# A change to a kernel

A Trainium2 kernel in raw Bass. Each change is traced through the code before it is run; then its result is given, and at the end why.

## The inputs

From the reference program:

~~~python
D_MODEL = 1024
BATCH = 1
SEQ = 256
DEPTH = 1
BRANCH_W = D_MODEL // 2
POOL_WINDOWS = (2, 4, 8, 16)
N_POOL_GROUPS = len(POOL_WINDOWS)
POOL_GROUP_W = BRANCH_W // N_POOL_GROUPS
DILATED_GROUPS = ((128, 1), (512, 4), (2048, 16))
N_ATT_GROUPS = len(DILATED_GROUPS)
HEAD_DIM = 64
HEADS_PER_GROUP = BRANCH_W // HEAD_DIM
N_ATT_HEADS = N_ATT_GROUPS * HEADS_PER_GROUP
QKV_W = N_ATT_HEADS * HEAD_DIM
Q_BLOCK = 128
NUM_BUCKETS = 32
MAX_DISTANCE = 1024
IN_W = 2 * BRANCH_W + 3 * QKV_W + BRANCH_W + 2 * D_MODEL
RMS_EPS = 1e-6
NEG_INF = -1e30
DEPTH_2 = 2
N_MIXERS = 2
N_CONV_LAYERS = (DEPTH_2 + N_MIXERS - 1) // N_MIXERS
N_ATTN_LAYERS = DEPTH_2 // N_MIXERS
CONV_WIDTH = 3
N_HEADS = 16
N_KV_HEADS = 4
HEAD_DIM_2 = D_MODEL // N_HEADS
GROUP = N_HEADS // N_KV_HEADS
WINDOW = 128
BLOCK = 128
NEG_INF_2 = -1e30
N_BUCKETS = 32
MAX_DISTANCE_2 = 128
PEER_HEADS = 8
N_KEYS = 128
N_EXPERTS = N_KEYS * N_KEYS
PEER_TOPK = 16
QUERY_DIM = 256
SUB_DIM = QUERY_DIM // 2
def setup_inputs(seed=0):
    out = dict(first_inputs(seed))
    for name, value in second_inputs(seed + 1).items():
        if name != "x":
            out[name + "_2"] = value
    return out
def setup_inputs(seed=0):
    import zlib
    import numpy as np
    out = dict(_drawn_inputs(seed))
    spreads = {}
    factors = {'b_gate': 8.0,
     'attn_norm_g_2': 8.0,
     'attn_sink_2': 8.0,
     'rel_bias_2': 8.0,
     'ffn_norm_g_2': 8.0,
     'peer_w_q_2': 3.716,
     'peer_subkeys_2': 3.732,
     'peer_u_2': 4.127,
     'peer_v_2': 3.7,
     'final_norm_g_2': 2.873}
    for name, (base, spread) in spreads.items():
        noise = np.random.default_rng([zlib.crc32(name.encode()), seed]).standard_normal(out[name].shape)
        drawn = base * np.exp(spread * noise) if base else spread * noise
        out[name] = __import__('jax').numpy.asarray(drawn.astype(out[name].dtype))
    for name, factor in factors.items():
        out[name] = (out[name] * factor).astype(out[name].dtype)
    return out
~~~

## The kernel

This version passes the check below. Parts that the changes do not touch are left out, as marked.

~~~python
from contextlib import ExitStack
import numpy as np
import concourse.bass as bass
from concourse import mybir
F32 = mybir.dt.float32
U32 = mybir.dt.uint32
ALU = mybir.AluOpType
ACT = mybir.ActivationFunctionType
AX_X = mybir.AxisListType.X
P = 128
SEQ = 256
D = 1024
TILES = SEQ // P
KC = D // P
# ... lines 15 to 17 left out
LOWEST = -3e38
UP = 2.0 ** 26
GUESS = float(0x5f3759df + 2 ** 30)
NEWTON = (3.0, 12.0, 768.0)
# ... lines 22 to 26 left out
HD = 64
POOL_GROUPS = 4
REL = 512
CLASSES = 4
CLASS = SEQ // CLASSES
# ... lines 32 to 37 left out
PEER_HEADS = 8
NKEYS = 128
TOPK = 16
EXPERTS = NKEYS * NKEYS
UNITS = PEER_HEADS * TILES
# ... lines 43 to 48 stand in the diff
PF_FFN = 68
PF_ALL = 84
C_ID, C_INV, C_IOTA = 0, 128, 1152
# ... lines 52 to 67 stand in the diff
SCORES_OUT_AT = {at_groups[-1] + 3: part for part, at_groups in PART_SLOTS.items()}
RESIDUAL_AT, ROOT_AT, SCALED_AT, TURN_AT, TURNED_ACT_AT, TURNED_DVE_AT = 29, 31, 33, 36, 37, 37
TURN2_AT, TURNED2_AT, KV2_AT, KV2_OUT_AT, Q2_AT, Q2_OUT_AT = 83, 85, (86, 87, 89, 90), 92, ((94, 96, 98, 100), (103, 105, 107)), 101
NORMS = [(0, 0), (0, 1), (1, 0), (2, 0), (1, 1), (2, 1), (3, 0), (3, 1), (4, 0), (4, 1), (5, 0), (5, 1), (6, 0), (6, 1)]
def landed_value(b, use):
    return 16 * sum(FILLS[b][:use + 1])
# ... lines 74 to 82 stand in the diff
def step(norm, tile):
    return NORMS.index((norm, tile)) + 1
# ... lines 85 to 89 left out
def bucket_table():
# ... lines 91 to 93 left out
    for n, (window, dil) in enumerate(GROUPS):
        apart = CLASSES * ((CLASS - 1) - np.arange(2 * CLASS)) if n else rel
# ... lines 96 to 103 left out
        half = 1 << g
        count = np.minimum(pos + half - 1, SEQ - 1) - np.maximum(pos - half, 0) + 1
# ... lines 106 to 108 left out
def build(nc, A, out):
    with ExitStack() as ctx:
        def sb(name, shape, dt=F32):
            return ctx.enter_context(nc.sbuf_tensor(name, shape, dt))
        def sem(name):
            return ctx.enter_context(nc.semaphore(name))
        bias_rows1 = nc.dram_tensor("bias_rows1", [HEADS1, ROWS1], F32)
        bias_rows2 = nc.dram_tensor("bias_rows2", [HEADS2, REL], F32)
        ps = [ctx.enter_context(nc.psum_tensor(f"ps{i}", [P, 1024], F32)) for i in range(4)]
        psA, psB, psC, psD = ps
        wbuf = sb("wbuf", [P, 3, KC, 512])
        x = sb("x", [P, TILES, D])
        xn = sb("xn", [P, TILES, D])
        hT = sb("hT", [P, KC, SEQ])
        gain_row = sb("gain_row", [P, D])
        pf = sb("pf", [P, PF_ALL])
        const = sb("const", [P, C_ALL])
# ... lines 126 to 130 left out
        rinv = sb("rinv", [P, TILES])
        small = sb("small", [P, 64])
# ... lines 133 to 135 left out
        iota16 = const[:, C_IOTA:C_IOTA + TOPK]
        def at(first, *shape):
            n = int(np.prod(shape))
            v = arena[:, first:first + n]
            if len(shape) == 2:
                v = v.rearrange("p (a b) -> p a b", a=shape[0])
            elif len(shape) == 3:
                v = v.rearrange("p (a b c) -> p a b c", a=shape[0], b=shape[1])
            return v
# ... lines 145 to 157 left out
        raw = at(23568, KC, SEQ)
# ... lines 159 to 175 left out
        ybT = at(26880, 4, SEQ)
        prod_a = at(0, 4 * SEQ)
# ... lines 178 to 184 stand in the diff
        gate_c1 = at(26880, 4, P)
# ... lines 186 to 192 stand in the diff
        cand = at(24736, TOPK * TOPK)
        onehot = at(24992, 2, TOPK, TOPK)
        gate_diag = at(24992, SINGLES * GROUP, P)
        top_v = at(25504, 2, TOPK)
        top_i = at(25536, 2, TOPK).bitcast(U32)
        sel_v = at(25568, TOPK)
# ... lines 199 to 204 stand in the diff
        gate = at(25712, 2, TOPK)
        dot = at(25744, 2, TOPK)
        act_e = at(25776, 2, TOPK)
        coef = at(25808, 2, TOPK)
        SUBK = 30080
        subk = at(SUBK, 16, NKEYS)
# ... lines 211 to 251 left out
        tile_turned = sem("tile_turned")
        tile_turned_act = sem("tile_turned_act")
        tile_turned_dve = sem("tile_turned_dve")
        dve_step = sem("dve_step")
# ... lines 256 to 277 left out
        conv_done = sem("conv_done")
        late_landed = [sem(f"late_landed{i}") for i in range(3)]
        near_done = sem("near_done")
        late_done = sem("late_done")
# ... lines 282 to 295 left out
        out2_done = sem("out2_done")
        queries_done = sem("queries_done")
# ... lines 298 to 303 stand in the diff
        expert_ready = sem("expert_ready")
        gate_ready = sem("gate_ready")
        landed = [sem(f"landed{e}") for e in range(RING)]
# ... lines 307 to 311 left out
        ring_free = sem("ring_free")
# ... lines 313 to 319 left out
        def cols(w, first, n):
            return w.rearrange("(k p) c -> p k c", p=P)[:, :, first:first + n]
        TURNED_TO = ((psA, psB), (psC, psD), (psD, psB), (psC, psD), (psA, psB))
        def bank1(u):
            return ps[2 + u // 2][:, (u % 2) * 512:(u % 2 + 1) * 512]
# ... lines 325 to 339 stand in the diff
            return (psB[:, 0:512], psC[:, 512:1024], psB[:, 512:1024])[i].rearrange("p (m t) -> p m t", m=4)
        def tile_columns(n, t):
# ... lines 342 to 344 left out
        def _(sp):
            sp.dma_start(x[:, 0], A["x"][0, 0:P]).then_inc(x_loaded[0], 16)
            sp.dma_start(const[:, C_ID:C_ID + P], A["const"][:, C_ID:C_ID + P]).then_inc(ident_loaded, 16)
            sp.dma_start(x[:, 1], A["x"][0, P:2 * P]).then_inc(x_loaded[1], 16)
            sp.dma_start(pf[:], A["pf"]).then_inc(param_loaded, 16)
            def load_heads(i, b, first):
                sp.wait_ge(chunk_done[b], ONE + i)
                for g in range(NG):
                    at_col = i * P + first + g * 512
                    to = first_landed[g] if i == 0 and b == 0 else w_landed[b]
# ... lines 355 to 374 left out
            for j in range(2):
# ... lines 376 to 378 left out
                sp.dma_start(wbuf[:, 2, 0:4], cols(A["w_proj_a"][0], j * 512, 512)).then_inc(w_landed[2], 16)
                sp.dma_start(wbuf[:, 2, 4:8], cols(A["w_proj_b"][0], j * 512, 512)).then_inc(w_landed[2], 16)
            load(0, 7, cols(A["w_out"][0], 0, 512))
# ... lines 382 to 395 stand in the diff
            for c in (2, 3):
                load(*QUERY_FILLS[0][c], cols(A["peer_w_q_2"][0], c * 512, 512))
# ... lines 398 to 401 left out
            sp.wait_ge(landed[place(UNITS - 1, TOPK - 1)], arrival(UNITS - 1, TOPK - 1))
            for c in range(2):
                sp.wait_ge(ring_free, RING + UNITS * TOPK - (2, 0)[c])
# ... lines 405 to 428 left out
        def _(pool):
# ... lines 430 to 445 left out
            for r in range(2):
                half = slice(r * CLASS, (r + 1) * CLASS)
# ... lines 448 to 452 left out
            pool.dma_start(wpool, A["w_pool"][0].rearrange("g c d -> c g d")).then_inc(wpool_loaded, 16)
            pool.wait_ge(pooled_done, 1)
            nc.gpsimd.memset(cu[:], 0.0).then_inc(pads_zero, 1)
            def gathers(layer):
                if layer:
                    pool.wait_ge(x_added, 7)
                for unit in range(UNITS * layer, UNITS * (layer + 1)):
                    pool.wait_ge(expert_ready, unit + layer + (1 if unit == UNITS * layer else 2))
# ... lines 461 to 480 stand in the diff
        @block.scalar
        def _(act):
            def norm(k, t):
                nc.scalar.activation(xn[:, t], x[:, t], ACT.Square, accum_out=sumsq[:, t:t + 1]).then_inc(sumsq_done, 1)
            def norm_in_halves(layer):
                act.wait_ge(x_half, layer + 1)
                nc.scalar.activation(xn[:, 1, 0:512], x[:, 1, 0:512], ACT.Square, accum_out=small[:, 56:57]).then_inc(sumsq_half, 1)
                if layer == 0:
                    act.wait_ge(half_turned, 1)
                    for c in range(4):
                        last = nc.scalar.activation(hT[:, c, P:SEQ], tile_columns(3, 1)[:, c], ACT.Copy,
                                                    scale=pf[:, PF_ATT + c:PF_ATT + c + 1])
# ... lines 493 to 544 left out
            for j in range(2):
                act.wait_ge(merged_done, j) if j else act.wait_ge(gates_done, 2)
                for n, (b, src, dst) in ((1, (1, psB, sig_b)), (0, (0, psA, sig_a))):
                    act.wait_ge(chunk_done[b], ONE + 6 + j)
                    for m in range(4):
                        bias = pf[:, PF_BG + 8 * n + 4 * j + m:PF_BG + 8 * n + 4 * j + m + 1]
# ... lines 551 to 560 left out
            nc.scalar.activation(gate_c, psB[:].rearrange("p (m t) -> p m t", m=4), ACT.Copy).then_inc(gc_copied, 1)
            act.wait_ge(near_done, 1)
            act.wait_ge(conv_done, 1)
# ... lines 564 to 570 stand in the diff
                act.wait_ge(queries_done, q + 1)
                if q > 1:
                    act.wait_ge(keys_done, q - 1)
                nc.scalar.activation(turned, products, ACT.Copy).then_inc(pq_copied, 1)
            def scores_out(layer, part):
# ... lines 576 to 582 stand in the diff
                    nc.scalar.activation(kept, keyed, ACT.Copy).then_inc(scores_ready, 1)
            def keys_out(t):
                to = slice(t * P, (t + 1) * P)
                act.wait_ge(kv2_done, 2 * t + 1)
                nc.scalar.activation(kT2[:, :, to], psA[:, 0:2 * P].rearrange("p (c t) -> p c t", c=2), ACT.Copy).then_inc(k2_copied, 1)
            def values_out(t):
                act.wait_ge(kv2_done, 2 * t + 2)
                if t == 0:
                    nc.scalar.activation(v2[:, t], psA[:, 512:768], ACT.Copy).then_inc(v2_copied, 1)
# ... lines 592 to 594 left out
            def peer(layer):
                base = UNITS * layer
# ... lines 597 to 616 left out
                def mix_single(unit, e):
# ... lines 618 to 622 left out
                    act.wait_ge(ring_free, unit * TOPK + e + 1)
                    nc.scalar.activation(diag[:, place(unit, e)], gate_diag[:, e - (TOPK - SINGLES * GROUP)], ACT.Copy, scale=act_e[:, b, e:e + 1])\
# ... lines 625 to 630 stand in the diff
                        for e in range(g * GROUP, (g + 1) * GROUP):
                            mix_single(base + v, e)
# ... lines 633 to 653 left out
                if layer == 0:
                    nc.scalar.activation(small[:, 60:61], ident[:, 0:1], ACT.Exp)
# ... lines 656 to 668 stand in the diff
                    act.wait_ge(probT2_done, n + 1)
                    if n > 1:
                        act.wait_ge(av2_done, n - 1)
                    nc.scalar.activation(probT2[:, n % 2], psD[:, 0:512], ACT.Copy).then_inc(probT2_copied, 1)
                def exp(n, a):
                    at_col = 2 * (n % 4) + a
                    act.wait_ge(max2_done, 2 * n + a + 1)
                    nc.scalar.activation(prob2[:, n % 3, a], prob2[:, n % 3, a], ACT.Exp, scale=-1.0,
                                         bias=small[:, 16 + at_col:17 + at_col],
                                         accum_out=small[:, 24 + at_col:25 + at_col]).then_inc(exp2_done, 1)
# ... lines 679 to 688 left out
            def last_heads_out():
                for n in range(8 * TILES - LAST_HEADS, 8 * TILES):
                    act.wait_ge(av2_done, n + 1)
                    nc.scalar.activation(hT[:, n % 8, P:2 * P], psD[:, 512:512 + P][:, ::-1], ACT.Copy).then_inc(att2_copied, 1)
            attend(0)
# ... lines 694 to 702 stand in the diff
            peer(1)
        @block.tensor
        def _(pe):
            mm = nc.tensor.matmul
            def turn(n, t, src, first=0):
                for c in range(first, KC):
                    last = nc.tensor.transpose(tile_columns(n, t)[:, c], src[:, t, c * P:(c + 1) * P], ident)
                last.then_inc(tile_turned, 1)
# ... lines 711 to 906 left out
            conv_columns(0, psA, 1, range(4)).then_inc(chunk_done[0], 1)
# ... lines 908 to 923 stand in the diff
            near(0, psD, NEAR)
            pe.wait_ge(conv_done, 1)
            near(1, psC, NEAR)
# ... lines 927 to 967 stand in the diff
                    last = mm(psA[:, c * P:(c + 1) * P], wbuf[:, b, k, c * P:(c + 1) * P], hT[:, k, t * P:(t + 1) * P],
# ... lines 969 to 977 left out
            def tile_queries(dst, t, c, j, first=0, end=KC):
                b, use = Q_FILLS[c]
                pe.wait_ge(w_landed[b], landed_value(b, use))
                for k in range(first, end):
                    last = mm(dst[:, j * P:(j + 1) * P], wbuf[:, b, k, j * P:(j + 1) * P], hT[:, k, t * P:(t + 1) * P], start=(k == 0), stop=(k == KC - 1))
                if j == 3 and end == KC:
                    last.then_inc(q2_done, 1)
# ... lines 985 to 1040 left out
            def peer(layer):
                base = UNITS * layer
                def weighted(unit, t, g):
                    n = unit * UNIT_GROUPS + g
                    for e in range(g * GROUP, (g + 1) * GROUP):
# ... lines 1046 to 1053 left out
                        last.then_inc(ring_free, 1)
                for n in range(UNITS * UNIT_GROUPS):
# ... lines 1056 to 1064 stand in the diff
                        if n == OUT_SLOTS[0]:
                            pe.wait_ge(conv_done, 3)
# ... lines 1067 to 1082 left out
                    if layer == 0:
# ... lines 1084 to 1092 left out
                        if n in KV2_AT[2:]:
                            h = KV2_AT[2:].index(n)
                            tile_values(0, h * KC // 2, (h + 1) * KC // 2)
# ... lines 1096 to 1105 stand in the diff
            pe.wait_ge(x_added, 3)
# ... lines 1107 to 1121 stand in the diff
            turn_first_half()
            tile_queries(psC[:, 512:1024], 0, 1, 3, 0, 4)
# ... lines 1124 to 1139 left out
            tile_queries(psD[:, 0:512], 1, 0, 0, 0, 5)
            pe.wait_ge(x_added, 7)
# ... lines 1142 to 1156 stand in the diff
            pe.wait_ge(att2_copied, 16)
            pe.wait_ge(scores_ready, NPARTS + 2)
            peer(1)
        @block.vector
        def _(dve):
            class Chain:
                first, n = 0, 0
                def link(self, ins):
                    self.n += 1
                    ins.then_inc(dve_step, 1)
                    dve.wait_ge(dve_step, self.first + self.n)
                def loop(self, i, per):
                    self.before, self.first, self.n, self.per = self.first + self.n, i * per + (self.first + self.n), 0, per
                def end(self, times):
# ... lines 1171 to 1207 left out
            def norm(k, t, gains, dst, halves=None):
                root_of(k, t, halves)
                scaled(t, gains, dst, halves)
# ... lines 1211 to 1369 left out
            def conv_late():
                dve.wait_ge(gc_copied, 3)
                dve.wait_ge(late_done, 2)
                link(nc.vector.tensor_tensor(cu[:, :, 1 + P:1 + SEQ], late_columns(1), gate_c1, ALU.mult))
                taps(1, cu[:, :, P:SEQ + 2], cacc1, P)
                dve.wait_ge(late_done, 3)
                nc.vector.tensor_tensor(cT[:, 4:8, P:SEQ], late_columns(2), cacc1, ALU.mult).then_inc(conv_done, 1)
            def peer(layer, attend=None):
                def apart():
                    dve.sem_inc(dve_waited, 1)
                def linked(ins):
                    link(ins)
                    apart()
                def topk_grid():
# ... lines 1384 to 1411 stand in the diff
                    link(nc.vector.tensor_scalar(sel_j, sel_p, 15, None, ALU.bitwise_and))
                    for p, sel in enumerate((sel_i, sel_j)):
                        last = nc.vector.tensor_tensor(onehot[:, p], sel.unsqueeze(2).to_broadcast([P, TOPK, TOPK]),
                                                       iota16.unsqueeze(1).to_broadcast([P, TOPK, TOPK]), ALU.is_equal)
                    link(last)
# ... lines 1417 to 1426 stand in the diff
                def largest(values, indices, srcs, r):
                    eight = slice(8 * r, 8 * r + 8)
                    for value, src in zip(values, srcs):
                        last = nc.vector.max(value[:, eight], src)
                    linked(last)
                    for value, index, src in zip(values, indices, srcs):
                        last = nc.vector.max_index(index[:, eight], value[:, eight], src)
                    linked(last)
# ... lines 1435 to 1443 left out
                def select(v, piece):
                    values, indices, srcs = key_views(v)
                    if piece == 0:
                        scores_of(v)
                        largest(values, indices, srcs, 0)
                    if piece == 1:
                        without_largest(values, srcs)
                    if piece == 2:
                        largest(values, indices, srcs, 1)
                    if piece == 3:
                        topk_grid()
                    if piece == 4:
                        largest([sel_v], [sel_p], [cand], 0)
# ... lines 1457 to 1463 stand in the diff
                        spread_keys()
                    if piece == 8:
                        topk_experts(v)
                def gates(v):
                    unit = base + v
# ... lines 1469 to 1474 stand in the diff
                        dve.wait_ge(landed[place(unit, e)], arrival(unit, e))
                        last = nc.vector.tensor_tensor_reduce(out=ring[:, place(unit, e), 0:D], in0=xn[:, v // PEER_HEADS],
                                                              in1=ring[:, place(unit, e), 0:D], scale=1.0, scalar=0.0,
                                                              op0=ALU.mult, op1=ALU.add,
# ... lines 1479 to 1521 stand in the diff
                        gates(v + 1)
# ... lines 1523 to 1608 left out
def kernel(**inputs):
    import concourse.bacc as bacc
    from concourse.bass_utils import run_bass_kernel_spmd
    def raw(name):
        return np.ascontiguousarray(inputs[name])
    def feature_columns(v):
        return np.ascontiguousarray(np.reshape(v, (-1, P)).T)
# ... lines 1616 to 1622 stand in the diff
    arrays["attn_w_o_2"] = np.ascontiguousarray(wo.reshape(2, 2, 4, HD, D).transpose(0, 2, 1, 3, 4).reshape(D, D))
# ... lines 1624 to 1635 left out
~~~

## The check

Each version is built for the chip and then run in the instruction-level simulator with its race detector on. The run must end, and the outputs must be finite and agree with the reference within bounds. A version can fail by a data race, a semaphore race, a deadlock, NaN or inf, wrong values, a read of memory that it has not written, or a refusal by the build. The simulator fills memory that was never written with NaN and refuses most reads of bytes that still belong to an earlier tile.

## Change 1, to the kernel above

~~~diff
--- before.py
+++ after.py
@@ -43,6 +43,7 @@
 GROUP = 2
 LAST_HEADS = 2
 RING = 9
+RING_ORDERS = ((0, 1, 7, 2, 3, 4, 5, 6, 8), tuple(range(RING)))
 UNIT_GROUPS = TOPK // GROUP
 SINGLES = 2
 PF_NORM, PF_CONV, PF_ATT, PF_POOL, PF_BG, PF_CW = 0, 8, 16, 24, 28, 44
@@ -52,16 +53,15 @@
 C_ALL = 1168
 FILLS = ([0] + [3] * 3 + [1] * 9, [3] * 4 + [1] * 9, [3] * 4 + [1] + [2] * 2 + [1] * 5)
 QUERY_FILLS = ((None, (0, 9), (1, 10), (2, 9)), ((1, 12), (2, 11), (0, 12)))
-FREED_BY = {(0, 9): ("queries", 7), (1, 10): ("queries", 8), (2, 9): ("queries", 9),
+FREED_BY = {(0, 9): ("queries", 12), (1, 10): ("queries", 14), (2, 9): ("queries", 16),
             (0, 10): ("q2", 3), (2, 10): ("q2", 4), (1, 11): ("kv2", 4)}
 KV_FILL, Q_FILLS, OUT_FILL = (1, 11), ((0, 10), (2, 10)), (0, 11)
 MIXER_FILLS = (((0, 7), (1, 7)), ((1, 9), (2, 8)))
 NEAR = P + 1
-PARTS = ((0, 0), (0, 0), (1, 0), (2, 0), (3, 0), (0, 1), (1, 1), (2, 1), (3, 1))
-NPARTS = len(PARTS)
-PART_SLOTS = {2: (1, 2, 4, 5), 3: (17, 18, 19, 20), 4: (27, 29, 31, 33), 5: (42, 44, 46, 48), 6: (52, 54, 56, 58),
-              7: (62, 64, 66, 68), 8: (71, 73, 75, 77)}
-OUT_SLOTS = (6, 7, 9, 10, 12, 13, 14, 16)
+NPARTS = UNITS
+PART_SLOTS = {2: (1, 3), 3: (11, 12), 4: (18, 20), 5: (22, 24), 6: (27, 29), 7: (32, 34), 8: (42, 44), 9: (46, 48),
+              10: (52, 54), 11: (56, 58), 12: (62, 64), 13: (66, 68), 14: (71, 73), 15: (75, 77)}
+OUT_SLOTS = (4, 6, 7, 9, 10, 13, 15, 16)
 QUERY_AT = {n: (part, m) for part, at_groups in PART_SLOTS.items() for m, n in enumerate(at_groups)}
 QUERIES_OUT_AT = {at_groups[-1] + 1: part for part, at_groups in PART_SLOTS.items()}
 KEYS_AT = {at_groups[-1] + 2: part for part, at_groups in PART_SLOTS.items()}
@@ -74,9 +74,10 @@
 def done_value(b, use):
     return sum(1 for u in range(use + 1) if (b, u) not in FREED_BY)
 def place(unit, e):
-    return (unit % UNITS * TOPK + e) % RING
+    return RING_ORDERS[unit // UNITS][(unit % UNITS * TOPK + e) % RING]
 def arrival(unit, e):
-    earlier = (UNITS * TOPK - place(unit, e) + RING - 1) // RING if unit >= UNITS else 0
+    turn = RING_ORDERS[0].index(place(unit, e))
+    earlier = (UNITS * TOPK - turn + RING - 1) // RING if unit >= UNITS else 0
     return 16 * (earlier + (unit % UNITS * TOPK + e) // RING + 1)
 def pair_value(layer, n, i=0):
     return layer * (UNITS * UNIT_GROUPS + SINGLES) + n + max(0, n - (UNITS * UNIT_GROUPS - SINGLES)) + i + 1
@@ -178,7 +179,9 @@
         prod_b = at(1024, 4 * SEQ)
         merged = at(2048, KC, SEQ)
         wpool = at(4096, 4, P)
-        late_w = [at(4112 + 4096 * i, KC, 512) for i in range(3)]
+        late_w = [at(4112 + 4096 * i, (KC, KC, KC // 2)[i], 512) for i in range(3)]
+        spare = const[:, C_INV:C_INV + 1024].rearrange("p (k c) -> p k c", k=2)
+        spare2 = xn[:, 1].rearrange("p (k c) -> p k c", k=2)
         gate_c = at(16400, 4, SEQ)
         cu = at(17424, 4, SEQ + 2)
         cacc = at(24992, 4, SEQ)
@@ -186,7 +189,7 @@
         cacc1 = at(27392, 4, P)
         cT = at(27904, KC, SEQ)
         ring = at(16, RING, 2 * D)
-        pqT = at(18464, 2, 4, P)
+        pqT = at(18464, 2, 2, P)
         diag = at(19488, RING, P)
         w4 = at(20640, KC, 512)
         scores = at(25856, TILES, 2 * PEER_HEADS, NKEYS)
@@ -199,6 +202,7 @@
         sel_p = at(25584, TOPK).bitcast(U32)
         sel_i = at(25600, TOPK).bitcast(U32)
         sel_j = at(25616, TOPK).bitcast(U32)
+        sel_ij = at(25600, 2, TOPK).bitcast(U32)
         key_ij = at(25632, 2, TOPK)
         expert = at(25664, 2, TOPK).bitcast(U32)
         gate_e = at(25696, TOPK)
@@ -298,6 +302,10 @@
         pq_copied = sem("pq_copied")
         mixer_out = sem("mixer_out")
         keys_done = sem("keys_done")
+        first_queries_done = sem("first_queries_done")
+        first_queries_copied = sem("first_queries_copied")
+        first_keys_done = sem("first_keys_done")
+        first_lists_read = sem("first_lists_read")
         scores_ready = sem("scores_ready")
         topk_done = sem("topk_done")
         gate_exp = sem("gate_exp")
@@ -325,15 +333,22 @@
         def bank2(n, a):
             return (psB, psC)[n % 2][:, a * 512:(a + 1) * 512]
         def part_views(layer, part):
-            c, t = PARTS[part]
-            half = slice(2 * part, 2 * part + 2) if part < 2 else slice(0, 4)
-            buf = 0 if part < 2 else (part - 1) % 2
-            if part < 2 and layer:
-                products, keyed = psA[:, 0:512], psA[:, 512:1024]
+            h, t = part % PEER_HEADS, part // PEER_HEADS
+            buf = (part - 1) % 2
+            if part == 1 and layer:
+                products, keyed = psA[:, 256:512], psA[:, 768:1024]
             else:
-                products, keyed = psC[:, buf * 512:(buf + 1) * 512], psD[:, buf * 512:(buf + 1) * 512]
-            return (products.rearrange("p (m t) -> p m t", m=4)[:, half], pqT[:, buf, half],
-                    keyed.rearrange("p (m n) -> p m n", m=4)[:, half], scores[:, t, 4 * c + half.start:4 * c + half.stop])
+                products, keyed = psC[:, buf * 512:buf * 512 + 256], psD[:, buf * 512:buf * 512 + 256]
+            return (products.rearrange("p (m t) -> p m t", m=2), pqT[:, buf],
+                    keyed.rearrange("p (m n) -> p m n", m=2), scores[:, t, 2 * h:2 * h + 2])
+        def first_views(layer):
+            held, first = ((psD, 0), (psB, 384))[layer]
+            return ([psA[:, m * 512:m * 512 + P] for m in range(2)], pqT[:, 1],
+                    held[:].rearrange("p (a c) -> p a c", a=2)[:, :, first:first + P])
+        def late_row(i, k):
+            if i < 2 or k < 4:
+                return late_w[i][:, k]
+            return spare[:, k - 4] if k < 6 else spare2[:, k - 6]
         def near_columns(src, n):
             return src[:].rearrange("p (m t) -> p m t", m=4)[:, :, 0:n]
         def late_columns(i):
@@ -382,14 +397,19 @@
             load(1, 7, cols(A["w_out"][0], 512, 512))
             load(2, 7, cols(A["conv_w_in_2"][0], 2 * D, 512))
             sp.wait_ge(mixed_done, 1)
-            for i, first in enumerate((D, 2 * D, 0)):
+            for i, first in enumerate((D, 2 * D)):
                 sp.dma_start(late_w[i], cols(A["conv_w_in_2"][0], first + 512, 512)).then_inc(late_landed[i], 16)
+            last_late = cols(A["conv_w_in_2"][0], 512, 512)
+            sp.dma_start(late_w[2], last_late[:, 0:4]).then_inc(late_landed[2], 16)
+            sp.dma_start(spare, last_late[:, 4:6]).then_inc(late_landed[2], 16)
             load(0, 8, cols(A["conv_w_in_2"][0], 0, 512))
             load(1, 8, cols(A["conv_w_in_2"][0], D, 512))
             sp.wait_ge(xn_done, step(1, 1))
             sp.dma_start(subk, A["subk"][0].rearrange("p (c n) -> p c n", c=16)).then_inc(subk_loaded, 16)
             sp.dma_start(gain_row[:], A["ffn_norm_g_2"][0].partition_broadcast(P)).then_inc(gain_loaded, 16)
             sp.dma_start(w4, cols(A["peer_w_q_2"][0], 0, 512)).then_inc(w4_landed, 16)
+            sp.wait_ge(tile_turned, 4)
+            sp.dma_start(spare2, last_late[:, 6:8]).then_inc(late_landed[2], 16)
             load(1, 9, cols(A["conv_w_out_2"][0], 0, 512))
             load(2, 8, cols(A["conv_w_out_2"][0], 512, 512))
             load(*QUERY_FILLS[0][1], cols(A["peer_w_q_2"][0], 512, 512))
@@ -461,20 +481,20 @@
                     for g in range(UNIT_GROUPS):
                         if unit == UNITS * layer and g == UNIT_GROUPS // 2:
                             pool.wait_ge(expert_ready, unit + layer + 2)
-                        if unit == 0 and 0 < g < 4:
-                            pool.wait_ge(late_done, g)
-                        if unit == 0 and g == 4:
-                            pool.wait_ge(conv_done, 3)
                         for e in range(g * GROUP, (g + 1) * GROUP):
+                            if unit == 0 and e in (3, 5, 7):
+                                pool.wait_ge(late_done, e // 2)
+                            if unit == 0 and e == 8:
+                                pool.wait_ge(conv_done, 3)
                             if unit == UNITS and e == RING - 2:
                                 pool.wait_ge(max2_done, 2 * HEADS2)
                             pool.wait_ge(ring_free, unit * TOPK + e + 1)
                             pool.sem_inc(pool_waited, 1)
-                            pool.indirect_dma_start(ring[:, place(unit, e)], None, A["peer_uv"],
+                            pool.indirect_dma_start(ring[:, place(unit, e)], None, A[f"peer_uv{layer}"],
                                                     bass.IndirectOffsetOnAxis(ap=expert[:, unit % 2, e:e + 1], axis=0))\
                                 .then_inc(landed[place(unit, e)], 16)
             gathers(0)
-            pool.wait_ge(ring_free, RING + UNITS * TOPK - 6)
+            pool.wait_ge(ring_free, RING + UNITS * TOPK - 5)
             pool.wait_ge(landed[place(UNITS - 1, TOPK - 2)], arrival(UNITS - 1, TOPK - 2))
             pool.dma_start(bias2[0][:, :, 0:SEQ], bass.AP(bias_rows2, P, [[1, P], [REL, HEADS2], [1, SEQ]])).then_inc(bias2_loaded[0], 16)
             gathers(1)
@@ -564,7 +584,22 @@
             nc.scalar.activation(gate_c[:, :, 0:NEAR], near_columns(psD, NEAR), ACT.Copy).then_inc(gc_copied, 1)
             def softmax_exp(unit):
                 act.wait_ge(topk_done, unit + (ONE + 1))
-                nc.scalar.activation(gate_e, sel_v, ACT.Exp, bias=small[:, 8:9], accum_out=small[:, 9:10]).then_inc(gate_exp, 1)
+                scale = 1.0 if unit % UNITS else rinv[:, 0:1]
+                nc.scalar.activation(gate_e, sel_v, ACT.Exp, bias=small[:, 8:9], scale=scale,
+                                     accum_out=small[:, 9:10]).then_inc(gate_exp, 1)
+            def first_queries_out(layer):
+                q = NPARTS * layer
+                products, turned, _ = first_views(layer)
+                act.wait_ge(first_queries_done, layer + 1)
+                if q:
+                    act.wait_ge(keys_done, q - 1)
+                nc.scalar.activation(turned[:, 0], products[0], ACT.Copy).then_inc(first_queries_copied, 1)
+                act.wait_ge(queries_done, q + 1)
+                nc.scalar.activation(turned[:, 1], products[1], ACT.Copy).then_inc(pq_copied, 1)
+            def first_scores_out(layer):
+                _, _, keyed = first_views(layer)
+                act.wait_ge(first_lists_read, layer + 1)
+                nc.scalar.activation(scores[:, 0, 0:2], keyed, ACT.Copy).then_inc(scores_ready, 1)
             def queries_out(layer, part):
                 q = NPARTS * layer + part
                 products, turned, _, _ = part_views(layer, part)
@@ -576,7 +611,7 @@
                 q = NPARTS * layer + part
                 _, _, keyed, kept = part_views(layer, part)
                 act.wait_ge(keys_done, q + 1)
-                if PARTS[part][1] == 0:
+                if part < PEER_HEADS:
                     act.wait_ge(xn_done, step(3 + 2 * layer, 0))
                     nc.scalar.activation(kept, keyed, ACT.Copy, scale=rinv[:, 0:1]).then_inc(scores_ready, 1)
                 else:
@@ -625,6 +660,9 @@
                         .then_inc(diag_done, 1)
                 for n in range(UNITS * UNIT_GROUPS):
                     v, g = n // UNIT_GROUPS, n % UNIT_GROUPS
+                    if layer == 0 and n == 2:
+                        queries_out(0, 1)
+                        scores_out(0, 1)
                     if n < UNITS * UNIT_GROUPS - SINGLES:
                         mix(base + v, g)
                     else:
@@ -656,13 +694,11 @@
             act.wait_ge(x_added, 3)
             turned_out(2, 0, PF_FFN)
             norm(3, 0)
-            queries_out(0, 0)
-            scores_out(0, 0)
+            first_queries_out(0)
+            first_scores_out(0)
             act.wait_ge(late_done, 1)
             nc.scalar.activation(gate_c1, late_columns(0), ACT.Copy).then_inc(gc_copied, 1)
             softmax_exp(0)
-            queries_out(0, 1)
-            scores_out(0, 1)
             peer(0)
             def attend(t):
                 def copy_probs(n):
@@ -694,9 +730,10 @@
             act.wait_ge(x_added, 7)
             turned_out(4, 0, PF_FFN + KC)
             norm(5, 0)
-            for part in range(2):
-                queries_out(1, part)
-                scores_out(1, part)
+            first_queries_out(1)
+            first_scores_out(1)
+            queries_out(1, 1)
+            scores_out(1, 1)
             softmax_exp(UNITS)
             attend(1)
             last_heads_out()
@@ -908,16 +945,16 @@
             conv_columns(1, psB, 1, range(4)).then_inc(chunk_done[1], 1)
             columns(psC, 2, 7)
             def near(i, dst, n):
-                pe.wait_ge(late_landed[i], 16)
+                pe.wait_ge(late_landed[i], (16, 16, 48)[i])
                 for m in range(4):
                     for k in range(KC):
-                        last = mm(dst[:, m * SEQ:m * SEQ + n], late_w[i][:, k, m * P:(m + 1) * P], hT[:, k, 0:n],
+                        last = mm(dst[:, m * SEQ:m * SEQ + n], late_row(i, k)[:, m * P:(m + 1) * P], hT[:, k, 0:n],
                                   start=(k == 0), stop=(k == KC - 1))
                 last.then_inc(near_done, 1)
             def late(i, ms, ks=range(KC)):
                 for m in ms:
                     for k in ks:
-                        last = mm(late_columns(i)[:, m], late_w[i][:, k, m * P:(m + 1) * P], hT[:, k, P:SEQ],
+                        last = mm(late_columns(i)[:, m], late_row(i, k)[:, m * P:(m + 1) * P], hT[:, k, P:SEQ],
                                   start=(k == 0), stop=(k == KC - 1))
                 if m == 3:
                     last.then_inc(late_done, 1)
@@ -927,41 +964,51 @@
             pe.wait_ge(gc_copied, 1)
             near(2, psB, P)
             def query_weights(layer, part):
-                c = PARTS[part][0]
+                c = part % PEER_HEADS // 2
                 if c == (0, 3)[layer]:
                     pe.wait_ge(w4_landed, (16, 48)[layer])
                     return w4
                 b, use = QUERY_FILLS[layer][c]
                 pe.wait_ge(w_landed[b], landed_value(b, use))
                 return wbuf[:, b]
+            def query_product(to, layer, part, m, first=0, end=KC):
+                t, col = part // PEER_HEADS, (2 * (part % 2) + m) * P
+                w = query_weights(layer, part)
+                for k in range(first, end):
+                    last = mm(to, w[:, k, col:col + P], hT[:, k, t * P:(t + 1) * P], start=(k == 0), stop=(k == KC - 1))
+                return last
             def queries(layer, part, m):
-                c, t = PARTS[part]
                 q = NPARTS * layer + part
-                w = query_weights(layer, part)
                 products, _, _, _ = part_views(layer, part)
-                first, count = (2 * part, 2) if part < 2 else (0, 4)
-                if m == first and q > 1:
+                if m == 0 and q > 1:
                     pe.wait_ge(pq_copied, q - 1)
-                if m == first and q == 2:
+                if m == 0 and q == 2:
                     pe.wait_ge(conv_done, 3)
-                for k in range(KC):
-                    last = mm(products[:, m - first], w[:, k, m * P:(m + 1) * P], hT[:, k, t * P:(t + 1) * P],
-                              start=(k == 0), stop=(k == KC - 1))
-                return last, m == first + count - 1
+                last = query_product(products[:, m], layer, part, m)
+                if m == 1:
+                    last.then_inc(queries_done, 1)
             def keys(layer, part):
-                c, t = PARTS[part]
                 q = NPARTS * layer + part
                 _, turned, keyed, _ = part_views(layer, part)
-                first, count = (2 * part, 2) if part < 2 else (0, 4)
                 pe.wait_ge(pq_copied, q + 1)
-                if q > 1:
-                    pe.wait_ge(scores_ready, q if part == 1 else q - 1)
-                elif q:
-                    pe.wait_ge(scores_ready, q)
+                pe.wait_ge(scores_ready, q if part == 1 else q - 1)
+                if part == 1:
+                    pe.wait_ge(expert_ready, q + layer)
+                for m in range(2):
+                    last = mm(keyed[:, m], turned[:, m], subk[:, 2 * (part % PEER_HEADS) + m], start=True, stop=True)
+                last.then_inc(keys_done, 1)
+            def first_head(layer, between):
+                q = NPARTS * layer
+                products, turned, keyed = first_views(layer)
+                query_product(products[0], layer, 0, 0).then_inc(first_queries_done, 1)
+                query_product(products[1], layer, 0, 1, 0, 5)
+                pe.wait_ge(first_queries_copied, layer + 1)
                 pe.wait_ge(subk_loaded, 16 * (layer + 1))
-                for m in range(count):
-                    last = mm(keyed[:, m], turned[:, m], subk[:, 4 * c + first + m], start=True, stop=True)
-                last.then_inc(keys_done, 1)
+                mm(keyed[:, 0], turned[:, 0], subk[:, 0], start=True, stop=True).then_inc(first_keys_done, 1)
+                query_product(products[1], layer, 0, 1, 5, KC).then_inc(queries_done, 1)
+                between()
+                pe.wait_ge(pq_copied, q + 1)
+                mm(keyed[:, 1], turned[:, 1], subk[:, 1], start=True, stop=True).then_inc(keys_done, 1)
             def tile_keys(t, c, first=0, end=KC):
                 b = KV_FILL[0]
                 for k in range(first, end):
@@ -1056,9 +1103,9 @@
                     v, g = n // UNIT_GROUPS, n % UNIT_GROUPS
                     weighted(base + v, v // PEER_HEADS, g)
                     if n in QUERY_AT:
-                        if QUERY_AT[n] == (5, 0):
+                        if QUERY_AT[n] == (PEER_HEADS, 0):
                             turned_in((2, 4)[layer], 1)
-                        query_part(layer, *QUERY_AT[n])
+                        queries(layer, *QUERY_AT[n])
                     if n in KEYS_AT:
                         keys(layer, KEYS_AT[n])
                     if layer == 0 and n in OUT_SLOTS:
@@ -1096,10 +1143,6 @@
                         for c in range(2):
                             if n in Q2_AT[c]:
                                 tile_queries(psC[:, c * 512:(c + 1) * 512], 0, c, Q2_AT[c].index(n))
-            def query_part(layer, part, m):
-                last, ends = queries(layer, part, m)
-                if ends:
-                    last.then_inc(queries_done, 1)
             mixer(1, 0, 0, cT, conv_done)
             mixer(1, 0, 1, cT, conv_done)
             late(0, range(1))
@@ -1107,15 +1150,12 @@
             turn(2, 0, x)
             late(0, range(1, 2), range(0, 5))
             turned_in(2, 0)
-            query_part(0, 0, 0)
-            query_part(0, 0, 1)
-            keys(0, 0)
-            late(0, range(1, 2), range(5, KC))
+            first_head(0, lambda: late(0, range(1, 2), range(5, KC)))
             late(0, range(2, 4))
             late(1, range(4))
             late(2, range(4))
-            query_part(0, 1, 2)
-            query_part(0, 1, 3)
+            queries(0, 1, 0)
+            queries(0, 1, 1)
             keys(0, 1)
             peer(0)
             pe.wait_ge(x_half, 1)
@@ -1142,15 +1182,14 @@
             turn(4, 0, x)
             tile_queries(psD[:, 0:512], 1, 0, 0, 5, KC)
             turned_in(4, 0)
-            query_part(1, 0, 0)
-            query_part(1, 0, 1)
-            keys(1, 0)
-            for j in range(1, 4):
+            first_head(1, lambda: tile_queries(psD[:, 0:512], 1, 0, 1, 0, 3))
+            tile_queries(psD[:, 0:512], 1, 0, 1, 3, KC)
+            for j in range(2, 4):
                 tile_queries(psD[:, 0:512], 1, 0, j)
             for j in range(4):
                 tile_queries(psD[:, 512:1024], 1, 1, j)
-            query_part(1, 1, 2)
-            query_part(1, 1, 3)
+            queries(1, 1, 0)
+            queries(1, 1, 1)
             keys(1, 1)
             pe.wait_ge(q2_copied, 4)
             attend(1)
@@ -1384,28 +1423,36 @@
                     grid = cand.rearrange("p (a b) -> p a b", a=TOPK)
                     linked(nc.vector.tensor_tensor(grid, top_v[:, 0].unsqueeze(2).to_broadcast([P, TOPK, TOPK]),
                                                  top_v[:, 1].unsqueeze(1).to_broadcast([P, TOPK, TOPK]), ALU.add))
-                def first_experts(r):
-                    half, sel = slice(8 * r, 8 * r + 8), (sel_i, sel_j)
-                    if r:
-                        linked(nc.vector.match_replace(cand, sel_v[:, 0:8], cand, LOWEST))
-                    linked(nc.vector.max(sel_v[:, half], cand))
-                    linked(nc.vector.max_index(sel_p[:, half], sel_v[:, half], cand))
-                    nc.vector.tensor_scalar(sel_i[:, half], sel_p[:, half], 4, None, ALU.logical_shift_right)
-                    link(nc.vector.tensor_scalar(sel_j[:, half], sel_p[:, half], 15, None, ALU.bitwise_and))
-                    for p in range(2):
-                        last = nc.vector.tensor_tensor(onehot[:, p, half], sel[p][:, half].unsqueeze(2).to_broadcast([P, 8, TOPK]),
-                                                       iota16.unsqueeze(1).to_broadcast([P, 8, TOPK]), ALU.is_equal)
-                    link(last)
-                    for p in range(2):
-                        last = nc.vector.tensor_tensor(onehot[:, p, half], onehot[:, p, half],
-                                                       top_i[:, p].unsqueeze(1).to_broadcast([P, 8, TOPK]), ALU.mult)
-                    link(last)
-                    for p in range(2):
-                        last = nc.vector.tensor_reduce(key_ij[:, p, half], onehot[:, p, half], AX_X, ALU.add)
-                    link(last)
-                    link(nc.vector.tensor_scalar(key_ij[:, 0, half], key_ij[:, 0, half], float(NKEYS), float(EXPERTS * layer), ALU.mult, ALU.add))
-                    nc.vector.tensor_tensor(expert[:, 0, half], key_ij[:, 0, half], key_ij[:, 1, half], ALU.add).then_inc(expert_ready, 1)
+                def first_lists():
+                    _, _, keyed = first_views(layer)
+                    for m, (arrived, count) in enumerate(((first_keys_done, layer + 1), (keys_done, NPARTS * layer + 1))):
+                        dve.wait_ge(arrived, count)
+                        apart()
+                        linked(nc.vector.max(top_v[:, m, 0:8], keyed[:, m]))
+                        linked(nc.vector.max_index(top_i[:, m, 0:8], top_v[:, m, 0:8], keyed[:, m]))
+                    dve.sem_inc(first_lists_read, 1)
+                def first_grid():
+                    grid = cand[:, 0:64].rearrange("p (a b) -> p a b", a=8)
+                    linked(nc.vector.tensor_tensor(grid, top_v[:, 0, 0:8].unsqueeze(2).to_broadcast([P, 8, 8]),
+                                                   top_v[:, 1, 0:8].unsqueeze(1).to_broadcast([P, 8, 8]), ALU.add))
+                def chosen(r, src, wide, shift):
+                    half = slice(8 * r, 8 * r + 8)
+                    picked = onehot[:, :, half, 0:wide]
+                    linked(nc.vector.max(sel_v[:, half], src))
+                    linked(nc.vector.max_index(sel_p[:, half], sel_v[:, half], src))
+                    nc.vector.tensor_scalar(sel_i[:, half], sel_p[:, half], shift, None, ALU.logical_shift_right)
+                    link(nc.vector.tensor_scalar(sel_j[:, half], sel_p[:, half], wide - 1, None, ALU.bitwise_and))
+                    link(nc.vector.tensor_tensor(picked, sel_ij[:, :, half].unsqueeze(3).to_broadcast([P, 2, 8, wide]),
+                                                 iota16[:, 0:wide].unsqueeze(1).unsqueeze(1).to_broadcast([P, 2, 8, wide]), ALU.is_equal))
+                    link(nc.vector.tensor_tensor(picked, picked, top_i[:, :, 0:wide].unsqueeze(2).to_broadcast([P, 2, 8, wide]), ALU.mult))
+                    link(nc.vector.tensor_reduce(key_ij[:, :, half], picked, AX_X, ALU.add))
+                    if layer and r == 0:
+                        dve.wait_ge(ring_free, RING + (base - 1) * TOPK)
+                    nc.vector.scalar_tensor_tensor(out=expert[:, 0, half], in0=key_ij[:, 0, half], scalar=float(NKEYS), in1=key_ij[:, 1, half],
+                                                   op0=ALU.mult, op1=ALU.add).then_inc(expert_ready, 1)
                 def first_largest():
+                    nc.vector.tensor_scalar(small[:, 8:9], sel_v[:, 0:1], rinv[:, 0:1], -1.0, ALU.mult, ALU.mult).then_inc(topk_done, 1)
+                def largest_sum():
                     nc.vector.tensor_scalar(small[:, 8:9], sel_v[:, 0:1], -1.0, None, ALU.mult).then_inc(topk_done, 1)
                 def topk_onehots():
                     nc.vector.tensor_scalar(sel_i, sel_p, 4, None, ALU.logical_shift_right)
@@ -1417,10 +1464,10 @@
                 def topk_experts(v):
                     unit = base + v
                     link(nc.vector.tensor_reduce(key_ij[:], onehot[:], AX_X, ALU.add))
-                    link(nc.vector.tensor_scalar(key_ij[:, 0], key_ij[:, 0], float(NKEYS), float(EXPERTS * layer), ALU.mult, ALU.add))
                     if v > 1 or layer:
                         dve.wait_ge(ring_free, RING + (unit - 1) * TOPK)
-                    nc.vector.tensor_tensor(expert[:, unit % 2], key_ij[:, 0], key_ij[:, 1], ALU.add).then_inc(expert_ready, 1)
+                    nc.vector.scalar_tensor_tensor(out=expert[:, unit % 2], in0=key_ij[:, 0], scalar=float(NKEYS), in1=key_ij[:, 1],
+                                                   op0=ALU.mult, op1=ALU.add).then_inc(expert_ready, 1)
                 def key_views(v):
                     return ([top_v[:, p] for p in range(2)], [top_i[:, p] for p in range(2)],
                             [scores[:, v // PEER_HEADS, 2 * (v % PEER_HEADS) + p] for p in range(2)])
@@ -1457,7 +1504,7 @@
                         without_largest([sel_v], [cand])
                     if piece == 5:
                         largest([sel_v], [sel_p], [cand], 1)
-                        first_largest()
+                        largest_sum()
                     if piece == 6:
                         topk_onehots()
                     if piece == 7:
@@ -1469,6 +1516,10 @@
                     dve.wait_ge(gate_exp, unit + 1)
                     link(nc.vector.reciprocal(small[:, 14:15], small[:, 9:10]))
                     nc.vector.tensor_scalar(gate[:, unit % 2], gate_e, small[:, 14:15], None, ALU.mult).then_inc(gate_ready, 1)
+                def pieces(v, e):
+                    if layer == 0 and v == 0:
+                        return range(2 * (e - 6), min(2 * (e - 5), 9)) if 6 <= e <= 10 else ()
+                    return (e - 1,) if 1 <= e < 10 else ()
                 def dots(v, g):
                     unit = base + v
                     for e in range(g * GROUP, (g + 1) * GROUP):
@@ -1479,43 +1530,41 @@
                                                               accum_out=dot[:, unit % 2, e:e + 1])
                         if e % GROUP == 1 or (v == UNITS - 1 and g >= UNIT_GROUPS - SINGLES):
                             last.then_inc(dots_done, 1)
-                        if v < UNITS - 1 and 1 <= e < 10:
-                            select(v + 1, e - 1)
+                        if v < UNITS - 1:
+                            for piece in pieces(v, e):
+                                select(v + 1, piece)
                 def tile_out():
                     dve.wait_ge(ring_free, RING + TOPK * (base + PEER_HEADS))
                     nc.vector.tensor_tensor(x[:, 0], psA[:], x[:, 0], ALU.add).then_inc(x_added, 1)
                 base = UNITS * layer
                 def scores_of(v):
-                    head, t = v % PEER_HEADS, v // PEER_HEADS
-                    part = head if v < 2 else PARTS.index((head // 2, t))
-                    dve.wait_ge(scores_ready, NPARTS * layer + part + 1)
+                    dve.wait_ge(scores_ready, NPARTS * layer + v + 1)
                     apart()
                 residual(1 + layer, 0)
                 turned_out((2, 4)[layer], 0, PF_FFN + KC * layer)
-                norm(3 + 2 * layer, 0, 2 + layer, xn)
+                first_lists()
+                first_grid()
+                chosen(0, cand[:, 0:64], 8, 3)
                 scores_of(0)
-                largest(*key_views(0), 0)
                 without_largest(key_views(0)[0], key_views(0)[2])
                 largest(*key_views(0), 1)
                 topk_grid()
-                if layer:
-                    dve.wait_ge(ring_free, RING + (base - 1) * TOPK)
-                first_experts(0)
+                linked(nc.vector.match_replace(cand, sel_v[:, 0:8], cand, LOWEST))
+                chosen(1, cand, TOPK, 4)
                 if layer:
                     queries2_out(1, 0, psD)
-                first_experts(1)
+                norm(3 + 2 * layer, 0, 2 + layer, xn)
                 first_largest()
                 if layer:
                     queries2_out(1, 1, psD)
-                if layer:
                     attend(1)
-                else:
-                    conv_late()
                 gates(0)
                 for n in range(UNITS * UNIT_GROUPS):
                     v, g = n // UNIT_GROUPS, n % UNIT_GROUPS
                     later = v < UNITS - 1
                     dots(v, g)
+                    if layer == 0 and n == 2:
+                        conv_late()
                     if v == PEER_HEADS and g == 5:
                         tile_out()
                     if later and g == 6:
@@ -1616,7 +1665,8 @@
     arrays = {n: raw(n) for n in ("x", "w_in", "rel_bias", "w_pool", "w_proj_a", "w_proj_b", "w_out", "final_gain",
                                   "conv_w_in_2", "conv_w_out_2", "attn_sink_2",
                                   "rel_bias_2", "ffn_norm_g_2", "peer_w_q_2", "final_norm_g_2")}
-    arrays["peer_uv"] = np.concatenate([raw("peer_u_2"), raw("peer_v_2")], axis=2).reshape(2 * EXPERTS, 2 * D)
+    for layer in range(2):
+        arrays[f"peer_uv{layer}"] = np.concatenate([raw("peer_u_2")[layer], raw("peer_v_2")[layer]], axis=1)
     qkv, wo = raw("attn_w_qkv_2")[0], raw("attn_w_o_2")[0]
     by_pairs = qkv[:, :D].reshape(D, 2, 2, 4, HD).transpose(0, 1, 3, 2, 4).reshape(D, D)
     arrays["attn_w_qkv_2"] = np.concatenate([by_pairs, qkv[:, D:]], axis=1)
~~~

### Trace

1. Hunks in order:
   - `RING_ORDERS`: new slot order for layer 0.
   - `FREED_BY`, `NPARTS`, `PART_SLOTS`, `OUT_SLOTS`: one part per head and tile, 16 in all.
   - `place`, `arrival`: follow the slot order.
   - Views: `late_w[2]` halved, with `spare` (const) and `spare2` (`xn[:, 1]`); `pqT` smaller; `sel_ij` added.
   - Four new semaphores, plus `part_views`, `first_views`, `late_row`.
   - SP: split load of `late_w[2]` and a wait on `tile_turned`.
   - Pool: late waits moved, two tables `peer_uv{layer}`, `- 6` becomes `- 5`.
   - ACT: first head split, part 1 of layer 0 moved to n == 2, exp scaled by `rinv`.
   - PE: `first_head`, two-column parts.
   - DVE: `first_lists`, `first_grid`, `chosen`, norm moved later, `conv_late` after n == 2, fused index arithmetic.
   - Host: two tables.

2. Ring slots. Slot s starts at 16 + 2048s. Layer 0 gathers e = 0..8 use slots 0, 1, 7, 2, 3, 4, 5, 6, 8. `late_w[0]` (4112) is slots 2-3, `late_w[1]` slots 4-5, the halved `late_w[2]` slot 6 only. e = 3 waits `late_done` 1, e = 5 waits 2, e = 7 waits 3. e = 8 waits `conv_done` 3, because slot 8 holds `gate_c` and most of `cu`. Slot 7 no longer has a late tenant. Every gather meets its tenant's release.

3. Arrival counts. In layer 0 gather k uses turn k % 9, and its count is 16(k//9 + 1). For slot 7 the turn is 2, so layer 0 made (256 - 2 + 8)//9 = 29 uses, k = 2..254. For slot 2 the turn is 3, giving 29, k = 3..255. For slot 3 (turn 4) it is 28. Layer 1 adds these correctly.

4. End of layer 0. The last gathers 251..255 sit in slots 8, 0, 1, 7, 2. Is Pool's bias load early? `RING + UNITS * TOPK - 5` means 251 releases, 0..250, and 250 is slot 6. The old wait, 250 releases, also ended at slot 6 (249 % 9). The threshold moves with slot 6. SP's c = 0 wait for 254 releases still covers slots 0 and 1; slot 7 now waits for gather 254. The address of `bias2` and SP's destinations are left out, so that is as far as the printed lines go.

5. Late weights. `late_row(2, k)`: k 0-3 in slot 6, 4-5 in const 128..1151, 6-7 in `xn[:, 1]`. `C_IOTA` 1152 survives, and so does the identity at 0..127. The const write follows `mixed_done`, after the pool branch that uses the inverses. `spare2` follows `tile_turned` 4, the fourth whole-tile turn; turn(2,0) is the later one for the expert layer. `near` waits for the full 48, three DMAs of 16, which the Trainium skill's DMA page requires for landed data. Could SP block something needed before the fourth turn? The next loads after `spare2` are the mixer's (1,9) and (2,8) and the query weights, used after `near`. No cycle appears in the printed lines.

6. First head, layer 0. Products are `psA[:,0:128]` and `psA[:,512:640]`; keys go to psD bank 0 and bank 1. ACT copies product 0 while PE writes product 1 in the other bank. DVE reads key 0 in psD bank 0 while PE writes key 1 in bank 1. The Trainium skill's PSUM page forbids one bank × quadrant for two engines at once; these are separate. ACT reads psD only after `first_lists_read`, incremented after `linked` waits. `keys(0,1)` overwrites psD bank 0 after `scores_ready` 1. Closed.

7. First head, layer 1. Products are again psA, following `turned_in(4, 0)`; keys are psB columns 384 and 896, one per bank. The interposed `tile_queries` uses psD bank 0, with j = 1 split 0..3 and 3..8 and no start between. Part 1 writes psA bank 0 after `first_queries_copied` 2 and `pq_copied` 17; its keys go to psA bank 1 after `scores_ready` 17 and `expert_ready` 18, which is `chosen(0)`: layer 0 gives 17. psB's attention logits come behind `keys(1,1)`.

8. `pqT` buffers. The first head uses buffer 1, part p uses (p-1) % 2. Part 2 waits `keys_done` 1. Layer 1's first head waits 15, which is part 14, buffer 1. Part 1 of layer 1 waits 16, part 15, buffer 0. All right.

9. Does moving `conv_late` deadlock? PE at n = 1 enters `queries(0,2,0)` and waits `conv_done` 3. DVE reaches `conv_late` after dots of e = 0..5. Those gathers need `ring_free` up to 6, within the initial 9, and `late_done` 1 and 2, issued before PE's peer loop. ACT reaches `gate_c1` after `late_done` 1, before `softmax_exp(0)`. DVE needs only `gate_exp`, `gc_copied` 3 and `late_done` 3. ACT's part 1 at n = 2 needs PE's `queries(0,1)`, issued before peer. DVE first needs `scores_ready` 2 at e = 6, after `conv_late`. No cycle.

10. Memory kept alive by that move. `gate_c1` (26880) and `cacc1` (27392) overlie tile 0 scores 8..15, heads 4-7. Part 4 is written there around n = 23, behind `conv_done` 3. cT's area from 27904 is tile 1's scores; part 8 is copied at 47, after output slot 16. PE's part 1 uses psC bank 0 while DVE reads psC bank 1.

11. Slot timing. Part 2's scores are copied at 6, needed at 8; part 3 at 15, needed at 16; part 4 at 23, needed at 24; part 15 at 80, needed at 112. Fill (0,9) serves parts 2, 3, 10, 11, hence 12 queries; (1,10) ends at part 13, hence 14; (2,9) at part 15, hence 16. The reload of `w4` is in omitted lines; its last layer 0 use moves to part 9.

12. Values. Unscaled scores keep their order under a positive `rinv`. The eight largest sums lie inside the 8 by 8 corner. `chosen(0, ..., 8, 3)` decodes p >> 3 and p & 7. `match_replace` on the full grid meets the same fp32 sums. Exp uses scale `rinv` and bias -max·`rinv`, after `norm` and `topk_done`. Experts drop the layer offset, matching a table per layer of shape [EXPERTS, 2D].

13. Operands. `picked` has free dims 2, 8, wide: three, within the 3-D patterns the Trainium skill's Vector operand page gives for tensor_tensor. `sel_ij` covers `sel_i` and `sel_j` exactly, written and linked first. Max reads one PSUM input. `scalar_tensor_tensor` reads `key_ij` after its link; integers stay below 2^14. The `expert` rewrite in layer 1 waits 9 + 240 releases.

14. Forecast: no fault is met in the printed lines. The riskiest access is the layer 0 gather into reordered slots, closed by `if unit == 0 and e in (3, 5, 7)` with `late_done, e // 2`. Remaining doubt is the omitted `w4` reload and the bias placement. A pass is expected.

Verdict before the run: it passes the check (chance of passing: 75 in 100).

### Result

The version passed the check. It also gave the right result on a Trainium2 chip.

## Why change 1 passed

A near version failed with a data race:

~~~text
PsumBankConflict: PSUM bank conflict (core 0): Activation READ(ps3) and the earlier DVE READ(ps3) both use PSUM bank 6, partitions 0-31, and nothing orders them: the earlier instruction is DVE instruction #227 and engine Activation is only synchronized with DVE instructions through #225.
Prior Instruction I-10442 : DVE MaxIndex out=[dt.uint32@arena_set+25536:[[32128, 128], [1, 8]]] in=[dt.float32@arena_set+25504:[[32128, 128], [1, 8]], dt.float32@ps3_set:[[1024, 128], [1, 128]]]  update:S[dve_step]++1
[cut]
~~~

From that version to this one:

~~~diff
--- before.py
+++ after.py
@@ -306,4 +306,5 @@
         first_queries_copied = sem("first_queries_copied")
         first_keys_done = sem("first_keys_done")
+        first_lists_read = sem("first_lists_read")
         scores_ready = sem("scores_ready")
         topk_done = sem("topk_done")
@@ -598,5 +599,5 @@
             def first_scores_out(layer):
                 _, _, keyed = first_views(layer)
-                act.wait_ge(keys_done, NPARTS * layer + 1)
+                act.wait_ge(first_lists_read, layer + 1)
                 nc.scalar.activation(scores[:, 0, 0:2], keyed, ACT.Copy).then_inc(scores_ready, 1)
             def queries_out(layer, part):
@@ -1430,4 +1431,5 @@
                         linked(nc.vector.max(top_v[:, m, 0:8], keyed[:, m]))
                         linked(nc.vector.max_index(top_i[:, m, 0:8], top_v[:, m, 0:8], keyed[:, m]))
+                    dve.sem_inc(first_lists_read, 1)
                 def first_grid():
                     grid = cand[:, 0:64].rearrange("p (a b) -> p a b", a=8)
~~~

It could most easily have broken at the first head's keys in `psD`. The change lets DVE read them straight from PSUM: `first_lists` runs `nc.vector.max` and `nc.vector.max_index` on `keyed[:, m]`. ACT then copies both halves into `scores[:, 0, 0:2]`.

`keys_done` says that PE wrote the second half; it says nothing about DVE's reads of the keys. The near version had ACT wait on `keys_done`. Its message names the DVE MaxIndex, instruction #227, writing at 25536 (`top_i`, m = 0) and reading 128 columns of `ps3`, with ACT synchronized with DVE only through #225. Bank 6 is the first half of `psD`, so the ACT read is the layer 0 copy in `first_scores_out`.

Both accesses are reads. The deciding rule is in the message and agrees with the Trainium skill's PSUM page: two engines may not use one bank and quadrant together, ScalarE and VectorE reads included.

Here `act.wait_ge(first_lists_read, layer + 1)` meets `dve.sem_inc(first_lists_read, 1)`. That increment follows the `linked` waits on `dve_step`, so all four reads have completed, not merely been issued. In layer 1 the same pair guards `psB`. PE's next write to `psD` bank 0, by `keys(0, 1)`, waits for `scores_ready` 1, which follows ACT's copy.

The trace in hindsight. The forecast was right. Step 6 decided it: it quoted "ACT reads psD only after `first_lists_read`, incremented after `linked` waits", exactly the line whose absence failed in the near version. Step 14 ranked the reordered gathers as riskiest instead; they held too.



Step 5 rested partly on left-out lines: the uses behind `mixed_done` and the first four whole-tile turns are not printed. Step 4 stopped at the unprinted address of `bias2`, and step 11 at the `w4` reload. The passing run raises no fault at those places, nor over the 3-D operands of step 13, whose build was accepted.

To carry over. When a change makes a second engine read a PSUM bank directly, check that the other reader of that bank waits for those reads to complete and not only for the producer's write; on trn2 two reads from ScalarE and VectorE collide as well.
